# A change to a kernel

A Trainium2 kernel in Tile. Each change is traced through the code before it is run; then its result is given, and at the end why.

## The inputs

From the reference program:

~~~python
D_MODEL = 1024
BATCH = 1
SEQ = 1024
DEPTH = 1
MEM_LEN = 256
HEAD_DIM = 64
Q_BLOCK = 128
EPS = 1e-6
SB_HEADS = 8
SB_WIDTH = SB_HEADS * HEAD_DIM
DIL_CONFIG = ((128, 1), (512, 4), (2048, 16))
N_DIL_GROUPS = 3
DIL_HEADS_PER_GROUP = 4
DIL_HEADS = N_DIL_GROUPS * DIL_HEADS_PER_GROUP
DIL_WIDTH = DIL_HEADS * HEAD_DIM
DIL_OUT_WIDTH = DIL_HEADS_PER_GROUP * HEAD_DIM
DIL_STREAM_KEYS = 128
ALIBI_MAX_BIAS = 8.0
MEM_HEADS = 4
MEM_HEAD_DIM = 128
MEM_WIDTH = MEM_HEADS * MEM_HEAD_DIM
N_BRANCHES = 3
IN_WIDTH = 3 * SB_WIDTH + 3 * DIL_WIDTH + MEM_WIDTH
IN_SPLITS = (SB_WIDTH, 2 * SB_WIDTH, 3 * SB_WIDTH,
             3 * SB_WIDTH + DIL_WIDTH, 3 * SB_WIDTH + 2 * DIL_WIDTH, 3 * SB_WIDTH + 3 * DIL_WIDTH)
PEER_HEADS = 8
PEER_KEYS = 128
PEER_EXPERTS = PEER_KEYS * PEER_KEYS
PEER_TOPK = 16
PEER_QDIM = 256
PEER_HALF = PEER_QDIM // 2
PEER_CHUNK = 128
kernel_name = 'hybrid_sb_dilated_mem_peer_block'
_drawn_inputs = setup_inputs
def setup_inputs(seed: int = 0) -> dict:
    key = jax.random.key(seed)
    ks = jax.random.split(key, 24)
    D = D_MODEL
    def nrm(k, shape, scale):
        return jax.random.normal(k, shape, jnp.float32) * scale
    def gain(k, n):
        return 1.0 + 0.02 * jax.random.normal(k, (DEPTH, n), jnp.float32)
    return {
        'x': nrm(ks[0], (BATCH, SEQ, D), 1.0),
        'mem': nrm(ks[1], (BATCH, MEM_LEN, D), 1.0),
        'g_mix': gain(ks[2], D),
        'g_mem': gain(ks[3], D),
        'w_in': nrm(ks[4], (DEPTH, D, IN_WIDTH), D ** -0.5),
        'w_mem_kv': nrm(ks[5], (DEPTH, D, 2 * MEM_WIDTH), D ** -0.5),
        'g_q_dil': gain(ks[6], HEAD_DIM),
        'g_k_dil': gain(ks[7], HEAD_DIM),
        'g_q_mem': gain(ks[8], MEM_HEAD_DIM),
        'g_k_mem': gain(ks[9], MEM_HEAD_DIM),
        'w_o_sb': nrm(ks[10], (DEPTH, SB_WIDTH, D), SB_WIDTH ** -0.5),
        'w_o_dil': nrm(ks[11], (DEPTH, DIL_OUT_WIDTH, D), DIL_OUT_WIDTH ** -0.5),
        'w_o_mem': nrm(ks[12], (DEPTH, MEM_WIDTH, D), MEM_WIDTH ** -0.5),
        'w_gate': nrm(ks[13], (DEPTH, D, N_BRANCHES * D), D ** -0.5),
        'b_gate': nrm(ks[14], (DEPTH, N_BRANCHES * D), 0.02),
        'w_out': nrm(ks[15], (DEPTH, D, D), D ** -0.5),
        'g_ffn': gain(ks[16], D),
        'w_peer_q': nrm(ks[17], (DEPTH, D, PEER_HEADS * PEER_QDIM), D ** -0.5),
        'peer_subkeys': nrm(ks[18], (DEPTH, PEER_HEADS, 2, PEER_KEYS, PEER_HALF), PEER_HALF ** -0.5),
        'peer_u': nrm(ks[19], (DEPTH, PEER_EXPERTS, D), D ** -0.5),
        'peer_v': nrm(ks[20], (DEPTH, PEER_EXPERTS, D), (PEER_HEADS * PEER_TOPK) ** -0.5),
    }
def setup_inputs(seed=0):
    import zlib
    import numpy as np
    out = dict(_drawn_inputs(seed))
    spreads = {}
    factors = {'g_mix': 5.316,
     'g_mem': 8.0,
     'g_q_dil': 8.0,
     'g_k_dil': 8.0,
     'g_q_mem': 8.0,
     'g_k_mem': 8.0,
     'b_gate': 8.0,
     'g_ffn': 42.388}
    for name, (base, spread) in spreads.items():
        noise = np.random.default_rng([zlib.crc32(name.encode()), seed]).standard_normal(out[name].shape)
        drawn = base * np.exp(spread * noise) if base else spread * noise
        out[name] = __import__('jax').numpy.asarray(drawn.astype(out[name].dtype))
    for name, factor in factors.items():
        out[name] = (out[name] * factor).astype(out[name].dtype)
    return out
~~~

## The kernel

This version passes the check below. Parts that the changes do not touch are left out, as marked.

~~~python
from contextlib import ExitStack
import concourse.bass as bass
import concourse.tile as tile
from concourse import mybir
from concourse._compat import with_exitstack
F32 = mybir.dt.float32
BF = mybir.dt.bfloat16
I32 = mybir.dt.int32
U32 = mybir.dt.uint32
AF = mybir.ActivationFunctionType
OP = mybir.AluOpType
AX = mybir.AxisListType.X
PSUM = bass.MemoryType.PSUM
DRAM = bass.MemoryType.DRAM
D = 1024
T = 1024
NT = T // 128
KD = D // 128
MEM = 256
EPS = 1e-6
HUGE = 1e30
SLOPES = [2.0 ** (-8.0 * (i + 1) / 12.0) for i in range(12)]
DIL = ((1, 1), (4, 4), (16, 7))
NB_SB = 12
F32R = mybir.dt.float32r
MANUAL = dict(engines={mybir.EngineType.Activation})
VERBOSE = True
GROUPS = (2, 2, 2, 2)
DENSE = (3, 4, 5)
ND = len(DENSE)
GATES = 3
RATE = (1900,) * 6 + (3600, 3600)
BETA = 1.0
GMAX = max(GROUPS)
NMAX = GMAX * 128
QB = 8
SETS = {AF.Exp: "natural_log_exp_and_others", AF.Ln: "natural_log_exp_and_others",
        AF.Gelu: "gelu_and_others", AF.Tanh: "gelu_and_others"}
class Pipe:
    def __init__(self):
        self.items = []
    def tick(self):
        for it in list(self.items):
            f = it.pop(0)
            if f is not None:
                f()
            if not it:
                self.items.remove(it)
    def push(self, *parts):
        self.items.append(list(parts))
    def flush(self):
        while self.items:
            self.tick()
@with_exitstack
def block_kernel(ctx: ExitStack, tc: tile.TileContext, io):
    nc = tc.nc
    pool = lambda name, bufs, **kw: ctx.enter_context(tc.tile_pool(name=name, bufs=bufs, **kw))
    gat = pool("gat", 7)
    gw = pool("gw", 2)
    keep = pool("keep", 4)
    tk = pool("tk", 1)
    ps = pool("ps", 4, space=PSUM)
    pg = pool("pg", 1, space=PSUM)
    dram = pool("dram", 1, space=DRAM)
    ctx.enter_context(tc.manual_schedule(**MANUAL))
    onehot = keep.tile([96, 32], BF, bufs=1)
    iota = keep.tile([128, 128], F32, bufs=1)
    front = ctx.enter_context(ExitStack())
    pool = lambda name, bufs: front.enter_context(tc.tile_pool(name=name, bufs=bufs))
    const = pool("const", 1)
    wp = pool("wp", 5)
    big = pool("big", 4)
    act = pool("act", 1)
    kvp = pool("kvp", 1)
    tmp = pool("tmp", 2)
    small = pool("small", 2)
    TD = ND * 128
    cost = [0.0]
    table = [None]
    def bank():
        return ps.tile([128, 512], F32, name="bank")
    def mm(out, lhsT, rhs, **kw):
        n = 1
        for d in rhs.shape[1:]:
            n *= d
        cost[0] += 4 * (n / 2.4 + 2.5) * out.shape[0] / 128
        nc.tensor.matmul(out, lhsT, rhs, **kw)
    def flip(out, in_):
        cost[0] += 120
        nc.tensor.transpose(out, in_, ident)
    def actf(out, in_, f, **kw):
        s = SETS.get(f)
        if s and table[0] != s:
            nc.scalar.preload_act_table_set(s)
            table[0] = s
        nc.scalar.activation(out, in_, f, **kw)
    nc.gpsimd.iota(iota, pattern=[[1, 128]], base=0, channel_multiplier=0,
                   allow_small_or_imprecise_dtypes=True)
    dmat = const.tile([128, 128], F32)
    nc.gpsimd.iota(dmat, pattern=[[1, 4], [4, 32]], base=0, channel_multiplier=0,
                   allow_small_or_imprecise_dtypes=True)
    rows = keep.tile([128, 4], F32, bufs=1)
    rint = keep.tile([128, 2], I32, bufs=1)
    nc.gpsimd.iota(rint[:, 0:1], pattern=[[0, 1]], base=0, channel_multiplier=1)
    nc.vector.tensor_scalar(rint[:, 1:2], rint[:, 0:1], 31, None, op0=OP.bitwise_and)
    nc.vector.tensor_scalar(rint[:, 0:1], rint[:, 0:1], 5, None, op0=OP.logical_shift_right)
    nc.vector.tensor_copy(rows[:, 0:2], rint)
    nc.vector.tensor_scalar(rows[:, 1:2], rows[:, 1:2], 4.0, None, op0=OP.mult)
    nc.vector.tensor_add(rows[:, 2:3], rows[:, 0:1], rows[:, 1:2])
    nc.vector.tensor_scalar(dmat, dmat, rows[:, 2:3], None, op0=OP.subtract)
    ident = keep.tile([128, 128], F32, bufs=1)
    nc.vector.tensor_scalar(ident, dmat, 0.0, None, op0=OP.is_equal)
    diagneg = const.tile([128, 128], F32)
    nc.vector.tensor_scalar(diagneg, dmat, 0.0, -HUGE, op0=OP.is_le, op1=OP.mult)
    ntri = const.tile([128, 128], F32)
    nc.vector.tensor_scalar(ntri, dmat, 0.0, -1.0, op0=OP.is_le, op1=OP.mult)
    nones = const.tile([128, 128], F32)
    nc.vector.memset(nones, -1.0)
    ones = const.tile([128, 128], F32)
    nc.vector.memset(ones, 1.0)
    ones64 = const.tile([128, 128], F32)
    nc.vector.memset(ones64, 0.0)
    nc.vector.memset(ones64[0:64, 0:64], 1.0)
    nc.vector.memset(ones64[64:128, 64:128], 1.0)
    iota16 = iota[:, :16]
    pj = tmp.tile([96, 32], I32, name="onm")
    nc.gpsimd.iota(pj, pattern=[[-1, 32]], base=0, channel_multiplier=1)
    nc.vector.tensor_scalar(pj, pj, 31, None, op0=OP.bitwise_and)
    nc.vector.tensor_scalar(onehot, pj, 0.0, None, op0=OP.is_equal)
    gofs, gwid, gnum, o = [], [], [], 0
    for dil, nb in DIL:
        gofs.append(o)
        gwid.append(128 if dil == 1 else 32)
        gnum.append(nb + 1 if dil == 1 else min(NT, nb + GMAX))
        o += gnum[-1] * gwid[-1]
    EW = max(o, 2 * NMAX, 2 * MEM)
    gaps = const.tile([128, o], F32)
    def gap_tables():
        d32 = tmp.tile([128, 32], F32, name="on")
        nc.vector.tensor_scalar(d32, iota[:, :32], 4.0, rows[:, 1:2], op0=OP.mult, op1=OP.subtract)
        for (dil, nb), o, w, num in zip(DIL, gofs, gwid, gnum):
            diff = dmat if dil == 1 else d32
            for bd in range(num):
                c = o + (num - 1 - bd) * w
                t = gaps[:, c:c + w]
                bad = tmp.tile([128, 128], F32, name="on")[:, :w]
                b2 = tmp.tile([128, 128], F32, name="onm")[:, :w]
# ... lines 148 to 151 left out
                if dil > 4:
                    gi = small.tile([128, 32], I32, name="gi")
# ... lines 154 to 158 left out
    vecs = const.tile([128, io["vecs"].shape[1]], F32)
# ... lines 160 to 164 left out
    hb = const.tile([128, 24], F32)
    nc.vector.tensor_scalar(hb, b_gate, 0.5, None, op0=OP.mult)
    gs = const.tile([128, 2], F32)
    nc.vector.tensor_scalar(gs[:, 0:1], gq_dil, 0.125, None, op0=OP.mult)
    nc.vector.tensor_scalar(gs[:, 1:2], gq_mem, 128.0 ** -0.5, None, op0=OP.mult)
    qpad = const.tile([128, 6, NMAX], F32)
    for i in range(6):
        h0 = 64 if i % 2 == 0 else 0
        nc.vector.memset(qpad[h0:h0 + 64, i, :], 0.0)
    c_sbk = dram.tile([4, 128, T], F32, name="c_sbk")
    c_sbv = dram.tile([4, 128, NT, 128], F32, name="c_sbv")
    c_dk = dram.tile([6, 128, T], F32, name="c_dk")
    c_dv = dram.tile([2, 128, NT, 128], F32, name="c_dv")
    c_dvc = dram.tile([4, T // 4, 4, 128], F32, name="c_dvc")
    c_mem = dram.tile([128, 2048], F32, name="c_mem")
    xres = dram.tile([NT, 128, D], F32, name="xres")
    b3d = dram.tile([NT, 4, 3, 4, 8, D], BF, name="b3d")
    h2d = dram.tile([ND, 128, KD, 128], F32, name="h2d")
    seld = dram.tile([ND, 128, 3, 128], F32, name="seld")
    gd = dram.tile([TD // 32, 128, 128, 32], F32, name="gd")
    def load(out, src):
        n = 4
        for d in out.shape:
            n *= d
        cost[0] -= BETA * n / 345.0
        nc.sync.dma_start(out, src)
    def weights(src):
        w = wp.tile([128, 8, 128], F32, name="w")
        n = src.shape[1]
        load(w[:, :n], src)
        return w
    def rstd_rows(ssq, n, dim):
        ms = tmp.tile([128, NMAX], F32, name="ms", bufs=1)
        nc.vector.tensor_scalar(ms[:, :n], ssq, 1.0 / dim, EPS, op0=OP.mult, op1=OP.add)
        y = tmp.tile([128, NMAX], F32, name="rs")
        actf(y[:, :n], ms[:, :n], AF.Ln)
        actf(y[:, :n], y[:, :n], AF.Exp, scale=-0.5)
        a = tmp.tile([128, NMAX], F32, name="nwa", bufs=1)
        nc.vector.tensor_mul(a[:, :n], y[:, :n], ms[:, :n])
        nc.vector.tensor_mul(a[:, :n], a[:, :n], y[:, :n])
        nc.vector.tensor_scalar(a[:, :n], a[:, :n], -0.5, 1.5, op0=OP.mult, op1=OP.add)
        nc.vector.tensor_mul(y[:, :n], y[:, :n], a[:, :n])
        return y
    def norm_T(xT, n, gain, out):
        p = bank()
        for k in range(KD):
            sq = tmp.tile([128, NMAX], F32, name="sq")
            actf(sq[:, :n], xT[:, k, :n], AF.Square)
            mm(p[:, :n], ones, sq[:, :n], start=k == 0, stop=k == KD - 1)
        yield
        y = rstd_rows(p[:, :n], n, D)
        for k in range(KD):
            nc.vector.scalar_tensor_tensor(out[:, k, :n], xT[:, k, :n], gain[:, k:k + 1], y[:, :n],
                                           op0=OP.mult, op1=OP.mult)
        yield
    def proj_T(w, h, n, off=0):
        p = bank()
        for k in range(KD):
            mm(p[:, :n], w[:, off + k, :], h[:, k, :n], start=k == 0, stop=k == KD - 1)
        return p
    def head_norm(p, n, dim, lhs, done):
        sq = tmp.tile([128, NMAX], F32, name="sq")
        actf(sq[:, :n], p[:, :n], AF.Square)
        def part():
            q = bank()
            mm(q[:, :n], lhs, sq[:, :n], start=True, stop=True)
            done(rstd_rows(q[:, :n], n, dim))
        return part
    def proj_v(w, hT, G, v, j0):
        p = bank()
        for i in range(G):
            for k in range(KD):
                mm(p[:, i * 128:(i + 1) * 128], hT[:, k, i * 128:(i + 1) * 128], w[:, k, :],
                   start=k == 0, stop=k == KD - 1)
        actf(v[:, j0:j0 + G, :], p[:, :G * 128].rearrange("p (g c) -> p g c", g=G), AF.Copy)
    def memory_kv(pipe):
        mT = big.tile([128, 8, MEM], F32, name="big")
        load(mT, io["memT"])
        mh = big.tile([128, 8, MEM], F32, name="big")
        yield from norm_T(mT, MEM, g_mem, mh)
        kv = big.tile([128, 2048], F32, name="big")
# ... lines 246 to 249 left out
            def done(y, p=p, h=h):
                nc.vector.scalar_tensor_tensor(kTm[:, h, :], p[:, :MEM], gk_mem, y[:, :MEM],
                                               op0=OP.mult, op1=OP.mult)
# ... lines 253 to 261 left out
    def stick_breaking(pipe, hT, n0, G, oT):
        N = G * 128
        t0 = n0 * 128
        nl = n0 + G - 1
        for p in range(4):
# ... lines 267 to 269 left out
            kv = big.tile([128, 2048], F32, name="big")
            kT = kv[:, :1024]
            v = kv[:, 1024:].rearrange("p (t c) -> p t c", t=NT)
            if n0:
                load(kT[:, :t0], c_sbk[p, :, :t0])
                load(v[:, :n0], c_sbv[p, :, :n0])
            pq = proj_T(wq, hT, N)
            q0 = 2 * (p % 3)
# ... lines 278 to 282 left out
            pk = proj_T(wk, hT, N)
            actf(kT[:, t0:t0 + N], pk[:, :N], AF.Copy)
            pipe.tick()
            yield
# ... lines 287 to 292 left out
            S = tmp.tile([128, 2, NMAX], F32, name="S", bufs=1)
            box = {}
            for b in range(nl, -1, -1):
                dg = b >= n0
                c0 = (b - n0) * 128 if dg else 0
                off = c0 + 128 if dg else 0
                z = bank().rearrange("p (s n) -> p s n", s=2)
                for s in range(2):
                    mm(z[:, s, c0:N], kT[:, b * 128:(b + 1) * 128], qpad[:, q0 + s, c0:N],
                       start=s == 0, stop=False, skip_group_check=True)
                    if dg:
                        mm(z[:, s, c0:c0 + 128], ident, diagneg, start=False, stop=False,
                           skip_group_check=True)
                e = tmp.tile([128, EW], F32, name="e")[:, :2 * NMAX].rearrange("p (s n) -> p s n", s=2)
                actf(e[:, :, c0:N], z[:, :, c0:N], AF.Abs)
                actf(e[:, :, c0:N], e[:, :, c0:N], AF.Exp, scale=-1.0)
                actf(e[:, :, c0:N], e[:, :, c0:N], AF.Ln, bias=1.0)
                sp = tmp.tile([128, 2, NMAX], F32, name="sp")
                nc.vector.scalar_tensor_tensor(sp[:, :, c0:N], z[:, :, c0:N], 0.0, e[:, :, c0:N],
                                               op0=OP.max, op1=OP.add)
                def part1(b=b, c0=c0, off=off, dg=dg, z=z, e=e, sp=sp, S=S):
                    for s in range(2):
                        mm(z[:, s, c0:N], ntri, sp[:, s, c0:N], start=False, stop=False,
                           skip_group_check=True)
                        if off < N:
                            mm(z[:, s, off:N], nones, S[:, s, off:N], start=False, stop=s == 1,
                               skip_group_check=True)
                    actf(e[:, :, c0:N], z[:, :, c0:N], AF.Exp)
                    if b:
# ... lines 322 to 325 left out
                def part2(b=b, c0=c0, e=e, p=p, v=v, box=box):
                    if b == nl:
                        box["o"] = bank()
                    for s in range(2):
                        mm(box["o"][64 * s:64 * s + 64, c0:N], v[:, b, 64 * s:64 * s + 64],
                           e[:, s, c0:N], start=b == nl, stop=b == 0, skip_group_check=True)
                    if b == 0:
                        nc.vector.tensor_copy(oT[:, p, :N], box["o"][:, :N])
# ... lines 334 to 336 left out
    def dilated(pipe, hT, n0, G, oT):
        N = G * 128
        t0 = n0 * 128
        for pp in range(2):
            ks, vs, b0s = [], [], []
            for g, (dil, nb) in enumerate(DIL):
# ... lines 343 to 347 left out
                cap = min(NT, nb + GMAX)
                pool_, name = (kvp, "k0") if g == 0 else (big, "big")
                kv = pool_.tile([128, cap * 128 if g == 0 else 2048], F32, name=name)
                k = kv[:, :cap * 128]
                w0 = (n0 - b0) * 128
                if n0:
                    load(k[:, :w0], c_dk[pr, :, b0 * 128:t0])
                if g == 0:
                    v = kvp.tile([128, cap, 128], F32, name="v")
                    vn = v[:, n0 - b0:n0 - b0 + G]
                    if n0:
                        load(v[:, :n0 - b0], c_dv[pp, :, b0:n0])
                else:
                    v = kv[:, 1024:].rearrange("p (h c d) -> p h c d", h=2, c=4)
                    vn = tmp.tile([128, 2, NMAX], F32, name="sp").rearrange("p s n -> p (s n)")
                    vn = vn[:, :N].rearrange("p (g c) -> p g c", c=128)
                pq = proj_T(wq, hT, N)
                def done_q(y, pq=pq, g=g):
                    for s in range(2):
                        r = slice(64 * s, 64 * s + 64)
                        nc.vector.scalar_tensor_tensor(qpad[r, 2 * g + s, :N], pq[r, :N], gs[r, 0:1],
                                                       y[r, :N], op0=OP.mult, op1=OP.mult)
# ... lines 370 to 374 left out
                def done_k(y, pk=pk, k=k, w0=w0, pr=pr):
                    nc.vector.scalar_tensor_tensor(k[:, w0:w0 + N], pk[:, :N], gk_dil, y[:, :N],
                                                   op0=OP.mult, op1=OP.mult)
                    if n0 + G < NT:
                        nc.scalar.dma_start(c_dk[pr, :, t0:t0 + N], k[:, w0:w0 + N])
# ... lines 380 to 384 left out
                if g == 0:
                    if n0 + G < NT:
                        nc.scalar.dma_start(c_dv[pp, :, n0:n0 + G], vn)
                else:
                    dst = c_dvc[pr - 2, n0 * 32:(n0 + G) * 32].rearrange("(t a) c d -> c a t d", a=32)
                    for c in range(4):
                        nc.scalar.dma_start(dst[c], vn[32 * c:32 * c + 32])
                pipe.tick()
                yield
                ks.append(k)
                vs.append(v)
                b0s.append(b0)
            for g in (1, 2):
                left = (n0 + G - b0s[g]) * 32
                for ch in range(0, left, 128):
                    m = min(128, left - ch)
                    load(vs[g][:m, ch // 128],
                                      c_dvc[2 * g - 2 + pp, b0s[g] * 32 + ch:b0s[g] * 32 + ch + m])
            for i in range(G):
                n = n0 + i
                on = tmp.tile([128, 128], F32, name="on")
                for s in range(2):
                    j = 2 * pp + s
                    P = tmp.tile([128, EW], F32, name="e")
                    chunks, col = [], 0
                    zs = bank(), bank()
                    zc = 0
                    for g, (dil, nb) in enumerate(DIL):
                        z = zs[g > 0]
                        w = gwid[g]
                        lo = max(0, n - nb) if g == 0 else b0s[g]
                        cnt = n - lo + 1
                        if g == 0:
                            k0 = (lo - b0s[0]) * 128
                            mm(z[:, :cnt * 128], qpad[:, s, i * 128:(i + 1) * 128], ks[0][:, k0:k0 + cnt * 128],
                               start=True, stop=True)
                            zg = z[:, :cnt * 128]
                            for x in range(cnt):
# ... lines 423 to 437 left out
                    mx = small.tile([128, 4], F32, name="mx", bufs=3)
# ... lines 439 to 444 left out
                    def part0(P=P, chunks=chunks, full=full, sts=[]):
                        sts.clear()
                        for c in range(0, len(chunks), 4):
# ... lines 448 to 451 left out
                            st = tmp.tile([128, 512], F32, name="pT")
# ... lines 453 to 460 left out
                    def part1(chunks=chunks, sts=sts, mx=mx, s=s, on=on, vs=vs):
                        oo = bank()
                        last = len(chunks) - 1
                        for x, (g, ch, m, _) in enumerate(chunks):
                            st = sts[x // 4][:, x % 4 * 128:x % 4 * 128 + 128]
                            if g == 0:
                                mm(oo[:, :64], st, vs[0][:, ch, 64 * s:64 * s + 64], start=x == 0,
                                   stop=x == last, skip_group_check=True)
                            else:
                                for c in range(4):
                                    mm(oo[32 * c:32 * c + 32, :64], st[:m, 32 * c:32 * c + 32],
                                       vs[g][:m, ch, c, 64 * s:64 * s + 64], start=False, stop=x == last,
                                       skip_group_check=True)
                        nc.vector.tensor_scalar(on[:, 64 * s:64 * s + 64], oo[:, :64], mx[:, 3:4],
                                                None, op0=OP.mult)
                    def part2(on=on, i=i, pp=pp):
                        pt = bank()
                        flip(pt[:, :128], on)
                        actf(oT[:, 4 + pp, i * 128:(i + 1) * 128], pt[:, :128], AF.Copy)
                    pipe.tick()
                    pipe.push(part0, part1, *([part2] if s else []))
                    yield
    def memory_attn(pipe, hT, n0, G, oT):
        N = G * 128
        kv = big.tile([128, 2048], F32, name="big")
        load(kv, c_mem)
        kTm = kv[:, :1024].rearrange("p (h m) -> p h m", h=4)
        vm = kv[:, 1024:].rearrange("p (m c) -> p m c", m=2)
        for h in range(4):
            pq = proj_T(weights(io["w_in"][NB_SB + 18 + h]), hT, N)
            box = {}
            def done(y, pq=pq, box=box):
                q = box["q"] = tmp.tile([128, NMAX], F32, name="q")
                nc.vector.scalar_tensor_tensor(q[:, :N], pq[:, :N], gs[:, 1:2], y[:, :N],
                                               op0=OP.mult, op1=OP.mult)
            def scores(h=h, box=box):
                z = bank().rearrange("p (g m) -> p g m", g=2)
                for i in range(G):
                    mm(z[:, i, :], box["q"][:, i * 128:(i + 1) * 128], kTm[:, h, :], start=True, stop=True)
                mx = box["mx"] = small.tile([128, 8], F32, name="mxm")
                nc.vector.tensor_reduce(mx[:, 0:G], z[:, :G, :], AX, OP.max)
                nc.vector.tensor_scalar(mx[:, 2:2 + G], mx[:, 0:G], -1.0, None, op0=OP.mult)
                P = box["P"] = tmp.tile([128, EW], F32, name="e")[:, :2 * MEM].rearrange("p (i m) -> p i m", i=2)
                for i in range(G):
                    actf(P[:, i, :], z[:, i, :], AF.Exp, bias=mx[:, 2 + i:3 + i],
                         accum_out=mx[:, 4 + i:5 + i])
                nc.vector.reciprocal(mx[:, 6:6 + G], mx[:, 4:4 + G])
            def mix(h=h, box=box):
                pt = bank()
                for i in range(G):
                    for m in range(2):
                        flip(pt[:, (2 * i + m) * 128:(2 * i + m + 1) * 128],
                             box["P"][:, i, m * 128:(m + 1) * 128])
                st = tmp.tile([128, 512], F32, name="pT")
                actf(st[:, :G * 256], pt[:, :G * 256], AF.Copy)
                o = bank()
                for i in range(G):
                    for m in range(2):
                        mm(o[:, i * 128:(i + 1) * 128], st[:, (2 * i + m) * 128:(2 * i + m + 1) * 128],
                           vm[:, m, h * 128:(h + 1) * 128], start=m == 0, stop=m == 1)
                box["on"] = on = tmp.tile([128, 2, 128], F32, name="onm")
# ... lines 522 to 524 left out
            def back(h=h, box=box):
                pt = bank()
                for i in range(G):
                    flip(pt[:, i * 128:(i + 1) * 128], box["on"][:, i, :])
                actf(oT[:, 6 + h, :N], pt[:, :N], AF.Copy)
            part = head_norm(pq, N, 128, ones, done)
            pipe.tick()
            pipe.push(part, scores, mix, back)
            yield
    BR = ((0, 4), (4, 2), (6, 4))
    def gating(pipe, hT, N, oT, mT):
        for n in range(8):
            for br, (k0, nk) in enumerate(BR):
                p = proj_T(weights(io["w_gate"][br * 8 + n]), hT, N)
                t = tmp.tile([128, EW], F32, name="e")
# ... lines 540 to 542 left out
                wo = weights(io["w_o"][n][:, k0:k0 + nk])
                y = bank()
                for k in range(nk):
                    mm(y[:, :N], wo[:, k, :], oT[:, k0 + k, :N], start=k == 0, stop=k == nk - 1)
                if br == 0:
                    nc.vector.scalar_tensor_tensor(mT[:, n, :N], t[:, :N], 1.0, y[:, :N], op0=OP.add,
                                                   op1=OP.mult)
                else:
                    nc.vector.scalar_tensor_tensor(t[:, :N], t[:, :N], 1.0, y[:, :N], op0=OP.add,
                                                   op1=OP.mult)
                    nc.vector.tensor_add(mT[:, n, :N], mT[:, n, :N], t[:, :N])
                yield 1
    def out_proj(mT, n0, G, x2):
        for i in range(G):
            load(x2[:, i, :], io["x"][n0 + i])
        for c in range(8):
            w = weights(io["w_out"][c])
            p = bank()
            for i in range(G):
                for k in range(8):
                    mm(p[:, i * 128:(i + 1) * 128], mT[:, k, i * 128:(i + 1) * 128], w[:, k, :],
                       start=k == 0, stop=k == 7)
            xs = x2[:, :G, c * 128:(c + 1) * 128]
# ... lines 566 to 569 left out
    def ffn_norm(x2, n0, G, h2T):
        gffn = gw.tile([128, D], F32, name="row")
        load(gffn, bass.AP(tensor=io["g_ffn"].tensor, offset=io["g_ffn"].offset,
                                        ap=[[0, 128], [1, D]]))
        for i in range(G):
            n = n0 + i
            nc.scalar.dma_start(xres[n], x2[:, i, :])
            h2 = big.tile([128, D], F32, name="big")
            st = small.tile([128, 4], F32, name="st")
# ... lines 579 to 589 left out
            for k in range(0, 8, 4):
                pt = bank()
                for j in range(4):
                    flip(pt[:, j * 128:(j + 1) * 128], h2[:, (k + j) * 128:(k + j + 1) * 128])
                actf(h2T[:, k:k + 4, i * 128:(i + 1) * 128], pt.rearrange("p (a b) -> p a b", a=4), AF.Copy)
            if n in DENSE:
                nc.scalar.dma_start(h2d[DENSE.index(n)], h2T[:, :, i * 128:(i + 1) * 128])
            for part in range(3 if n not in DENSE else 0):
                b = gw.tile([128, D], BF, name="part")
# ... lines 599 to 605 left out
    def top16(vals, idx, data):
        nc.vector.max(vals[:, 0:8], data)
        nc.vector.max_index(idx[:, 0:8], vals[:, 0:8], data)
        nc.vector.match_replace(data, vals[:, 0:8], data, -3e38)
        nc.vector.max(vals[:, 8:16], data)
        nc.vector.max_index(idx[:, 8:16], vals[:, 8:16], data)
    def select(pipe, h2T, n0, G, out):
        N = G * 128
        subk = big.tile([128, 16, 128], F32, name="big")
        load(subk, io["subk"])
        scs = [tk.tile([128, 16, 128], F32, name=f"sc{i}") for i in range(G)]
        for hp in range(16):
            p = proj_T(weights(io["w_pq"][hp]), h2T, N)
            q = tmp.tile([128, NMAX], F32, name="q")
            actf(q[:, :N], p[:, :N], AF.Copy)
            def part(hp=hp, q=q):
                z = bank()
                for i in range(G):
                    mm(z[:, i * 128:(i + 1) * 128], q[:, i * 128:(i + 1) * 128], subk[:, hp, :],
                       start=True, stop=True)
                for i in range(G):
                    actf(scs[i][:, hp, :], z[:, i * 128:(i + 1) * 128], AF.Copy)
            pipe.tick()
            pipe.push(part)
            yield
        pipe.flush()
        side.append(topk(n0, G, scs, out))
    def topk(n0, G, scs, out):
        for i in range(G):
            s16 = tk.tile([128, 8, 2, 16], F32, name="s16")
            i16 = tk.tile([128, 8, 2, 16], U32, name="i16")
# ... lines 637 to 640 left out
            f16 = tk.tile([128, 8, 2, 16], F32, name="f16")
            nc.vector.tensor_copy(f16, i16)
            ts = tk.tile([128, 8, 16], F32, name="ts")
            pos = tk.tile([128, 8, 16], U32, name="pos")
            for h in range(8):
                cand = room[:, h % 4 * 256:h % 4 * 256 + 256].rearrange("p (a b) -> p a b", a=16)
                nc.vector.tensor_add(cand, s16[:, h, 0, :, None].to_broadcast([128, 16, 16]),
                                     s16[:, h, 1, None, :].to_broadcast([128, 16, 16]))
                top16(ts[:, h, :], pos[:, h, :], cand.rearrange("p a b -> p (a b)"))
                yield
            sel = room[:, 1024:1280].rearrange("p (a b) -> p a b", a=2)
            for half in range(2):
                ab = tk.tile([128, 8, 16], U32, name="ab")
                if half == 0:
                    nc.vector.tensor_scalar(ab, pos, 4, None, op0=OP.logical_shift_right)
                else:
                    nc.vector.tensor_scalar(ab, pos, 15, None, op0=OP.bitwise_and)
                af = room[:, 1280:1408].rearrange("p (a b) -> p a b", a=8)
                nc.vector.tensor_copy(af, ab)
                for h in range(8):
                    oh = room[:, h % 4 * 256:h % 4 * 256 + 256].rearrange("p (a b) -> p a b", a=16)
                    nc.vector.tensor_tensor(oh, af[:, h, :, None].to_broadcast([128, 16, 16]),
                                            iota16[:, None, :].to_broadcast([128, 16, 16]), OP.is_equal)
                    nc.vector.tensor_mul(oh, oh, f16[:, h, half, None, :].to_broadcast([128, 16, 16]))
                    nc.vector.tensor_reduce(sel[:, half, h * 16:(h + 1) * 16], oh, AX, OP.add)
                    if h % 2:
# ... lines 667 to 669 left out
            ge = room[:, 1536:1664].rearrange("p (a b) -> p a b", a=8)
            nc.vector.tensor_sub(ge, ts, ts[:, :, 0:1].to_broadcast([128, 8, 16]))
            actf(ge, ge, AF.Exp)
            sm = room[:, 1664:1672]
            nc.vector.tensor_reduce(sm, ge, AX, OP.add)
            nc.vector.reciprocal(sm, sm)
            nc.vector.tensor_mul(ge, ge, sm[:, :, None].to_broadcast([128, 8, 16]))
            yield
            pt = bank()
            if n0 + i in DENSE:
                flip(pt[:, 0:128], sel[:, 0, :])
                flip(pt[:, 128:256], sel[:, 1, :])
                flip(pt[:, 256:384], ge.rearrange("p a b -> p (a b)"))
                st = room[:, :384].rearrange("p (a b) -> p a b", a=3)
                actf(st, pt[:, :384].rearrange("p (a b) -> p a b", a=3), AF.Copy)
                nc.scalar.dma_start(seld[DENSE.index(n0 + i)], st)
                stored.append(n0 + i)
                yield
                continue
            flip(pt[:, 0:128], idx)
            flip(pt[:, 128:256], ge.rearrange("p a b -> p (a b)"))
            iT = keep.tile([128, 128], I32, name="iT")
            nc.vector.tensor_copy(iT, pt[:, 0:128])
            gT = keep.tile([128, 128], F32, name="gT")
            nc.vector.tensor_copy(gT, pt[:, 128:256])
            out.append((n0 + i, iT, gT))
            yield
    def phase1(gidx, n0, G, out):
        N = G * 128
        pipe = Pipe()
        xT = big.tile([128, 8, NMAX], F32, name="big")
        load(xT[:, :, :N], io["xT"][:, :, n0 * 128:n0 * 128 + N])
        hT = big.tile([128, 8, NMAX], F32, name="big")
        yield from norm_T(xT, N, g_mix, hT)
        if gidx == 0:
            yield from memory_kv(pipe)
            gap_tables()
        oT = act.tile([128, 10, NMAX], F32, name="oT")
        yield from stick_breaking(pipe, hT, n0, G, oT)
        yield from dilated(pipe, hT, n0, G, oT)
        yield from memory_attn(pipe, hT, n0, G, oT)
        mT = big.tile([128, 8, NMAX], F32, name="big")
        pipe.flush()
        yield from gating(pipe, hT, N, oT, mT)
        x2 = big.tile([128, GMAX, D], F32, name="big")
        yield from out_proj(mT, n0, G, x2)
        h2T = big.tile([128, 8, NMAX], F32, name="big")
        yield from ffn_norm(x2, n0, G, h2T)
        yield from select(pipe, h2T, n0, G, out)
    def experts(n, iT, gT):
        po = pg.tile([128, D], F32, name="po")
        row = gw.tile([128, D], F32, name="row")
        nc.sync.dma_start(row, xres[n])
        late = None
        for j in range(32):
            c, jj = divmod(j, QB)
            if jj == 0:
                b3 = gw.tile([96, D], BF, name="b3")
                nc.sync.dma_start(b3, b3d[n, c].rearrange("s q j d -> (s q j) d"))
            acts = gw.tile([128, 4], F32, name="acts")
            uvs = []
            for q in range(4):
                tok = 32 * q + j
                uv = gat.tile([128, 2 * D], F32, name="uv")
                uvs.append(uv)
                nc.gpsimd.indirect_dma_start(out=uv, out_offset=None, in_=io["uv"],
                                             in_offset=bass.IndirectOffsetOnAxis(ap=iT[:, tok:tok + 1], axis=0))
                pb = pg.tile([128, D], F32, name="pb")
                r = q * 8 + jj
                for hh in range(2):
                    nc.tensor.matmul(pb[:, hh * 512:(hh + 1) * 512], onehot[:, r:r + 1].to_broadcast([96, 128]),
                                     b3[:, hh * 512:(hh + 1) * 512], start=True, stop=True)
                nc.vector.scalar_tensor_tensor(uv[:, :D], uv[:, :D], 1.0, pb, op0=OP.mult, op1=OP.mult,
                                               accum_out=acts[:, q:q + 1])
                if late is not None and q == 0:
                    late()
                    late = None
                if q == 3:
                    ge = gw.tile([128, 4], F32, name="gel")
                    actf(ge, acts, AF.Gelu)
                    wz = gw.tile([128, 4, 32], F32, name="wz")
                    nc.vector.memset(wz, 0.0)
                    nc.vector.tensor_mul(wz[:, :, j], ge, gT.rearrange("p (q j) -> p q j", q=4)[:, :, j])
                    def late(j=j, uvs=uvs, wz=wz):
                        for hh in range(2):
                            for q in range(4):
                                nc.tensor.matmul(po[32 * q:32 * q + 32, hh * 512:(hh + 1) * 512], wz[:, q, :],
                                                 uvs[q][:, D + hh * 512:D + (hh + 1) * 512], start=j == 0,
                                                 stop=j == 31, skip_group_check=True)
                yield
        late()
        nc.vector.tensor_add(row, row, po)
        nc.scalar.dma_start(io["out"][n], row)
    def mmr(out, lhsT, rhs, **kw):
        cost[0] += rhs.shape[-1] / 2.4 + 3
        nc.tensor.matmul(out, lhsT, rhs, **kw)
    def gate_matrix():
        for i in range(ND):
            sl = tmp.tile([128, 3, 128], F32, name="pT")
            load(sl, seld[i])
            for tb in range(4):
                sg = [big.tile([128, 64, 32], F32, name="big") for _ in range(2)]
                for t4 in range(0, 32, 4):
                    p = bank()
                    for x in range(4):
                        t = tb * 32 + t4 + x
                        ab = tmp.tile([128, 2, 128], F32, name="onm")
                        nc.vector.tensor_scalar(ab[:, 0, :], iota, sl[:, 0, t:t + 1], sl[:, 2, t:t + 1],
                                                op0=OP.is_equal, op1=OP.mult)
                        nc.vector.tensor_scalar(ab[:, 1, :], iota, sl[:, 1, t:t + 1], None,
                                                op0=OP.is_equal)
                        mm(p[:, x * 128:(x + 1) * 128], ab[:, 1, :], ab[:, 0, :], start=True, stop=True)
                    pv = p.rearrange("p (t i) -> p t i", t=4)
                    for h in range(2):
                        actf(sg[h][:, :, t4:t4 + 4].rearrange("p i t -> p t i"),
                             pv[:, :, h * 64:(h + 1) * 64], AF.Copy)
                    yield
                for h in range(2):
                    nc.scalar.dma_start(gd[i * 4 + tb, :, h * 64:(h + 1) * 64, :], sg[h])
    C = 2
    def dense():
        st = ctx.enter_context(ExitStack())
        dp = st.enter_context(tc.tile_pool(name="dp", bufs=2))
        hh = dp.tile([128, KD, TD], F32R, name="hh", bufs=1)
        hl = dp.tile([128, KD, TD], F32R, name="hl", bufs=1)
        acc = dp.tile([128, ND, D], F32, name="acc", bufs=1)
        for i in range(ND):
            r = dp.tile([128, KD, 128], F32, name="ur")
            load(r, h2d[i])
            c = slice(i * 128, (i + 1) * 128)
            actf(hh[:, :, c], r, AF.Copy)
            nc.vector.tensor_sub(hl[:, :, c], r, hh[:, :, c])
            load(acc[:, i, :], xres[DENSE[i]])
        yield
        def split(src, name, bufs):
            r = dp.tile([128, D], F32, name=name + "r")
            load(r, src)
            hi = dp.tile([128, D], F32R, name=name + "h", bufs=bufs)
            lo = dp.tile([128, D], F32R, name=name + "l", bufs=bufs)
            actf(hi, r, AF.Copy)
            nc.vector.tensor_sub(lo, r, hi)
            return hi, lo
        us, vs, ws = {}, {}, {}
        gt = {}
        us[0] = split(io["uT"][0], "u", 2)
        for c in range(128 // C):
            for x in range(C):
                e = c * C + x
                if e % 4 == 0:
                    gt = dp.tile([128, TD // 32, 4, 32], F32, name="g")
                    load(gt, gd[:, :, e:e + 4, :].rearrange("b p i t -> p b i t"))
                if e + 1 < 128:
                    us[e + 1] = split(io["uT"][e + 1], "u", 2)
                vs[x] = split(io["v"][e], "v", C)
                uh, ul = us.pop(e)
                a = bank()
                for k in range(KD):
                    kc = slice(k * 128, (k + 1) * 128)
# ... lines 828 to 830 left out
                w = dp.tile([128, TD], F32, name="w")
# ... lines 832 to 834 left out
                wh = dp.tile([128, TD], F32R, name="wh", bufs=C)
                wl = dp.tile([128, TD], F32R, name="wl", bufs=C)
                actf(wh, w, AF.Copy)
                nc.vector.tensor_sub(wl, w, wh)
                ws[x] = wh, wl
                yield
            for i in range(ND):
                for half in range(2):
                    o = bank()
                    f = slice(half * 512, (half + 1) * 512)
                    for x in range(C):
                        wh, wl = (z[:, i * 128:(i + 1) * 128] for z in ws[x])
                        vh, vl = (z[:, f] for z in vs[x])
                        mmr(o, wh, vh, start=x == 0, stop=False)
                        mmr(o, wh, vl, start=False, stop=False)
                        mmr(o, wl, vh, start=False, stop=x == C - 1)
                    nc.vector.tensor_add(acc[:, i, f], acc[:, i, f], o)
                    yield
        for i in range(ND):
            nc.sync.dma_start(io["out"][DENSE[i]], acc[:, i, :])
    ready, side, stored = [], [], []
    def sides(n):
        while n and side:
            if next(side[0], 0) == 0:
                side.pop(0)
            n -= 1
    gates = gate_matrix()
    def rest():
        n0 = 0
        for g in range(len(GROUPS)):
            for stage in phase1(g, n0, GROUPS[g], ready):
                if g == GATES and stage in (1, 2):
                    while len(stored) < ND:
                        sides(1)
                    if stage == 2:
                        while next(gates, 0) != 0:
                            pass
                    else:
                        next(gates, 0)
                        next(gates, 0)
                yield
            n0 += GROUPS[g]
        front.close()
        yield from dense()
    state = {"filler": rest(), "spent": 0.0}
    def fill(nside):
        c = cost[0]
        if next(state["filler"], 0) == 0:
            state["filler"] = None
        state["spent"] += cost[0] - c + 50
        c = cost[0]
        sides(nside)
        cost[0] = c
    due = 0.0
    done = 0
    while done < NT - ND or state["filler"] is not None:
        if ready:
            n, iT, gT = ready.pop(0)
            due = state["spent"]
            for _ in experts(n, iT, gT):
                due += RATE[n]
                while state["filler"] is not None and state["spent"] < due:
                    fill(1)
            done += 1
            if VERBOSE:
                print("tile", n, "filler", state["spent"], "due", due)
        else:
            fill(4)
    if VERBOSE:
        print("filler", state["spent"])
def kernel(**inputs):
# ... lines 906 to 910 left out
    def blocks(w):
        k, n = w.shape
        return w.reshape(k // 128, 128, n // 128, 128).transpose(2, 1, 0, 3)
# ... lines 914 to 938 left out
    io = {k: nc.dram_tensor("in_" + k, v.shape, F32, kind="ExternalInput").ap() for k, v in arrays.items()}
    io["out"] = nc.dram_tensor("out", (NT, 128, D), F32, kind="ExternalOutput").ap()
# ... lines 941 to 945 left out
~~~

## The check

Each version is built for the chip and then run in the instruction-level simulator with its race detector on. The run must end, and the outputs must be finite and agree with the reference within bounds. A version can fail by a data race, a semaphore race, a deadlock, NaN or inf, wrong values, a read of memory that it has not written, or a refusal by the build. The simulator fills memory that was never written with NaN and refuses most reads of bytes that still belong to an earlier tile. Tile gives a tile its slot at its first write; tiles of one tag take their slots in the order in which the code first writes them, while other ready work may be reordered; a deadlock over slots is found when the kernel is built. The race detector takes semaphore waits and drains, with what follows from them, as order. Queue order serves between TensorE's matmuls and transposes, except in the row-tile case below; on another engine it does not order a compute instruction's write after an earlier compute instruction's read, whatever the distance. It also counts as data races, when nothing orders them, two engines on one PSUM bank and 32-partition quadrant, reads included; two matmuls from different row tiles of one tiling mode into one bank and quadrant; and two Pool instructions in which different Q7 cores both read or both write the same 16 partitions, the cores being counted from each operand's start partition. A wait on an engine's compute instruction covers its earlier compute instructions. Most reads of SBUF or PSUM bytes last written under another tensor's name are refused, padding included.

## Change 1, to the kernel above

~~~diff
--- before.py
+++ after.py
@@ -29,8 +29,9 @@
 DENSE = (3, 4, 5)
 ND = len(DENSE)
 GATES = 3
-RATE = (1900,) * 6 + (3600, 3600)
-BETA = 1.0
+PAUSE = 2
+RATE = (3600,) * 8
+BETA = 0.0
 GMAX = max(GROUPS)
 NMAX = GMAX * 128
 QB = 8
@@ -55,7 +56,7 @@
 def block_kernel(ctx: ExitStack, tc: tile.TileContext, io):
     nc = tc.nc
     pool = lambda name, bufs, **kw: ctx.enter_context(tc.tile_pool(name=name, bufs=bufs, **kw))
-    gat = pool("gat", 7)
+    gat = pool("gat", 6)
     gw = pool("gw", 2)
     keep = pool("keep", 4)
     tk = pool("tk", 1)
@@ -69,11 +70,12 @@
     pool = lambda name, bufs: front.enter_context(tc.tile_pool(name=name, bufs=bufs))
     const = pool("const", 1)
     wp = pool("wp", 5)
-    big = pool("big", 4)
+    big = pool("big", 5)
     act = pool("act", 1)
     kvp = pool("kvp", 1)
     tmp = pool("tmp", 2)
     small = pool("small", 2)
+    gm = pool("gm", 4)
     TD = ND * 128
     cost = [0.0]
     table = [None]
@@ -114,8 +116,9 @@
     nc.vector.tensor_scalar(diagneg, dmat, 0.0, -HUGE, op0=OP.is_le, op1=OP.mult)
     ntri = const.tile([128, 128], F32)
     nc.vector.tensor_scalar(ntri, dmat, 0.0, -1.0, op0=OP.is_le, op1=OP.mult)
-    nones = const.tile([128, 128], F32)
-    nc.vector.memset(nones, -1.0)
+    none = const.tile([128, 1], F32)
+    nc.vector.memset(none, -1.0)
+    nones = none.to_broadcast([128, 128])
     ones = const.tile([128, 128], F32)
     nc.vector.memset(ones, 1.0)
     ones64 = const.tile([128, 128], F32)
@@ -764,28 +767,44 @@
         cost[0] += rhs.shape[-1] / 2.4 + 3
         nc.tensor.matmul(out, lhsT, rhs, **kw)
     def gate_matrix():
+        late = None
         for i in range(ND):
-            sl = tmp.tile([128, 3, 128], F32, name="pT")
-            load(sl, seld[i])
+            yield i
+            sl = gm.tile([128, 3, 128], F32, name="sl", bufs=1)
+            nc.sync.dma_start(sl, seld[i])
+            yield i
+            yield i
             for tb in range(4):
                 sg = [big.tile([128, 64, 32], F32, name="big") for _ in range(2)]
-                for t4 in range(0, 32, 4):
-                    p = bank()
-                    for x in range(4):
+                for t4 in range(0, 32, 2):
+                    abs_ = []
+                    for x in range(2):
                         t = tb * 32 + t4 + x
-                        ab = tmp.tile([128, 2, 128], F32, name="onm")
+                        ab = gm.tile([128, 2, 128], F32, name="ab")
                         nc.vector.tensor_scalar(ab[:, 0, :], iota, sl[:, 0, t:t + 1], sl[:, 2, t:t + 1],
                                                 op0=OP.is_equal, op1=OP.mult)
                         nc.vector.tensor_scalar(ab[:, 1, :], iota, sl[:, 1, t:t + 1], None,
                                                 op0=OP.is_equal)
-                        mm(p[:, x * 128:(x + 1) * 128], ab[:, 1, :], ab[:, 0, :], start=True, stop=True)
-                    pv = p.rearrange("p (t i) -> p t i", t=4)
-                    for h in range(2):
-                        actf(sg[h][:, :, t4:t4 + 4].rearrange("p i t -> p t i"),
-                             pv[:, :, h * 64:(h + 1) * 64], AF.Copy)
-                    yield
-                for h in range(2):
-                    nc.scalar.dma_start(gd[i * 4 + tb, :, h * 64:(h + 1) * 64, :], sg[h])
+                        abs_.append(ab)
+                    if late:
+                        late()
+                    def late(abs_=abs_, sg=sg, t4=t4, i=i, tb=tb):
+                        p = bank()[:, :256]
+                        for x, ab in enumerate(abs_):
+                            mm(p[:, x * 128:(x + 1) * 128], ab[:, 1, :], ab[:, 0, :], start=True, stop=True)
+                        pv = p.rearrange("p (t i) -> p t i", t=2)
+                        for h in range(2):
+                            actf(sg[h][:, :, t4:t4 + 2].rearrange("p i t -> p t i"),
+                                 pv[:, :, h * 64:(h + 1) * 64], AF.Copy)
+                        if t4 == 30:
+                            for h in range(2):
+                                nc.scalar.dma_start(gd[i * 4 + tb, :, h * 64:(h + 1) * 64, :], sg[h])
+                    yield i
+                late()
+                late = None
+                for _ in range(PAUSE):
+                    yield i
+        yield ND
     C = 2
     def dense():
         st = ctx.enter_context(ExitStack())
@@ -860,18 +879,16 @@
             n -= 1
     gates = gate_matrix()
     def rest():
-        n0 = 0
+        n0 = built = 0
         for g in range(len(GROUPS)):
             for stage in phase1(g, n0, GROUPS[g], ready):
-                if g == GATES and stage in (1, 2):
-                    while len(stored) < ND:
+                if stage and built < ND:
+                    want = sum(n < n0 for n in DENSE)
+                    while len(stored) < want:
                         sides(1)
-                    if stage == 2:
-                        while next(gates, 0) != 0:
-                            pass
-                    else:
-                        next(gates, 0)
-                        next(gates, 0)
+                    for _ in range(999 if stage == 2 else 3 if g == GATES else 2):
+                        if built < want:
+                            built = next(gates)
                 yield
             n0 += GROUPS[g]
         front.close()
~~~

### Trace

1. The diff, hunk by hunk.
- Constants: `PAUSE = 2`, `RATE` 3600 for all tiles, `BETA = 0.0`. These alter the Python interleave of `experts` and the filler.
- `gat` bufs 7 to 6: tag `uv`, [128, 2048] F32, 8 KiB a slot.
- `big` bufs 4 to 5 (8 KiB a slot). New pool `gm`: tags `sl` (1 slot) and `ab` (4 slots).
- `nones` becomes a step-0 broadcast of `none` [128, 1], used as matmul lhsT.
- `gate_matrix`: steps of 2 tokens, matmuls and copies deferred in `late`, `sg` still on tag `big`, `bank()` on `ps`, stores to `gd`.
- `rest`: gate steps now run at every truthy stage of any group with `built < want`.

2. SBUF space, per partition. `gat` loses 8192 B, `big` gains 8192 B. `gm` adds `sl` 3·128·4 = 1536 B and `ab` 4·1024 = 4096 B. `nones` drops 512 B for a small padded `none`. Net growth is about 5 KiB. The total cannot be formed: the `vecs` width and parts of `topk` are left out. The trade of a `gat` slot and of `nones` suggests a tight budget, so a refusal stays possible but is not shown.

3. Is a broadcast lhsT legal? `mm(z[:, s, off:N], nones, S[:, s, off:N], ...)` reads partition step one row, free step 0, count 128, fp32 in SBUF. The Trainium skill does not say whether a stationary operand may have step 0. The passing code builds `onehot[:, r:r + 1].to_broadcast([96, 128])` as lhsT, in bf16, which shows the form is accepted for that dtype only. `nc.vector.memset(none, -1.0)` writes the one column read, so the values equal the old tile. Small residual risk of refusal.

4. `gat` with 6 slots. Trip j writes uv 0..3. Trip j+1, q = 0 writes a fifth, then `late()` reads the four of trip j. Peak need is 5 slots, and 6 suffice. The sixth (q = 1) comes after `late()` in trace order, and q = 2 waits only on matmuls already traced.

5. `want` per group, with `DENSE = (3, 4, 5)`: n0 = 0 gives 0, n0 = 2 gives 0, n0 = 4 gives 1, n0 = 6 gives 3. In group 2, `while len(stored) < want: sides(1)` runs `topk` of group 1, appended at the end of its `select`, until tile 3 is stored. The loop ends. `seld[0]` is thus written in trace order before `nc.sync.dma_start(sl, seld[i])`. For group 3, `stored` holds 3 entries before any step, so `seld[1]` and `seld[2]` are written too.

6. Step count. Per i: 3 yields, plus 4·(16 + 2) = 72, total 75. `gating` gives `yield 1` 48 times. Group 2 takes 2 steps each: room for 96 steps in `gating`. The yields of `out_proj` are left out; the old code tested `stage in (1, 2)`, so a 2 is yielded somewhere after, and that would drain whatever is left with `range(999)` until `built == want`. The first `yield i` with i = 1 sets `built = 1` before `seld[1]` is read, and `late` was flushed by `late(); late = None`. Group 3 takes 144 of 150 steps in `gating`, the rest right after it in `out_proj`, ending on `yield ND`. No `StopIteration`: `built < want` fails after that.

7. Tag `big`, can the slots run out? At `gating`: `xT`, `subk`, the `kv` tiles of the attention branches are dead (`pipe.flush()` precedes it). Live are `hT`, `mT`, and `sg[0]`, `sg[1]`: 4. At a `tb` change, the final `late()` traces the last copies and both `nc.scalar.dma_start(gd[...], sg[h])` before the next `sg` pair is first written, so each new write waits only for earlier-traced stores; one takes the fifth slot. `x2` is first written after `gating`, when `hT` has had its last read: `mT`, `x2`, two `sg` is 4. If the drain falls later, in `ffn_norm`: `x2`, `h2T`, `h2`, two `sg` is 5, still within bufs. The old code held the same pair with 4 slots. If an `sg` pair were left open across a group boundary it would matter; each i is complete by stage 2, so none is.

8. Tag `bank`, 4 slots. `late` takes `bank()`, writes it by 2 matmuls and reads it by 2 copies within one call. Gate steps run at `yield 1`, where no `y` bank is live. `p` in `gating` is consumed in lines left out, before or via a closure; at most one or two banks are live then. No wait on a later-traced instruction appears.

9. PSUM flags in `late`: x = 0 writes columns 0:128, x = 1 columns 128:256, each `start=True, stop=True`. The Trainium skill, PSUM — Partial Sum Buffer, states that a first matmul clears bits and not data, so x = 0's result survives. The copies read only `p[:, :256]`, all written. Only ScalarE reads the bank, after both matmuls.

10. Closure and indices. `late` binds `abs_`, `sg`, `t4`, `i`, `tb` by default. Trip t4 = 0: writes two `ab`, `late` is None. Trip t4 = 2: writes two more (4 live, bufs 4), then runs `late` of t4 = 0, filling `sg[h][:, :, 0:2]`. Trip t4 = 4 needs the slots of trip 0, read by matmuls traced in trip 2. Trip t4 = 30 runs late of 28; the call after the loop runs 30, columns 30:32, then stores. All 32 columns are written. `t` runs to 3·32 + 31 = 127; `gd` index to 11 of `TD // 32` = 12. `pv` is [128, 2, 128] and the slice [128, 2, 64] matches the `p t i` view of `sg`.

11. `sl` with one slot: the load for i + 1 waits on the Vector reads of i, all traced earlier. It is issued on the sync queue, where it can hold later loads, but those reads depend on `ab` slots freed by earlier-traced matmuls, so no cycle forms. `sl` now has its own tag and no longer holds a `pT` slot across stages.

12. Manual schedule on Activation keeps trace order there. Every wait found in steps 4 to 11 points to an earlier-traced instruction, so that order is executable. A ScalarE `gd` store reads `sg` written by ScalarE copies; Tile tracks that dependency as before.

13. New `RATE` and `BETA`: the filler runs further ahead of `experts`. `keep` has 4 slots for `iT`, `gT`. Entries come for tiles 0, 1, 2, 6, 7. The fifth, tile 7, needs tile 0's slot, whose `experts` runs as soon as it is ready and completes before the `else: fill(4)` path. `topk` of group 3 comes far later. With `BETA = 0` `spent` only grows, so each `while` ends. Tag `row` (2 slots): one held by `experts`, one for `gffn`, which is consumed in its group. If the filler ends during an `experts` call with `topk` of group 3 pending, `fill` would call `next(None)`; `dense` costs roughly 128·24·163 + 64·6·6·216 ≈ 1.0e6 against 128·3600 = 460800 per tile, and `fill(1)` runs `sides` on each of its 500 yields, so `topk` finishes first.

14. `front.close()` then `dp` reuses space; `gm` closes with `front`, and `gates` is finished by then.

15. Weighing. No certain fault was found. The possible ones are an SBUF overflow at build (step 2), a refusal of the fp32 broadcast lhsT (step 3), and a slot cycle through lines left out. The riskiest new access is the `sg` pair held on tag `big` across `gating` stages; `big = pool("big", 5)` and the `late()` after the t4 loop close it. The forecast is a pass.

Verdict before the run: it passes the check (chance of passing: 66 in 100).

### Result

The version passed the check.

## Why change 1 passed

A near version produced NaN or inf:

~~~text
NonfiniteError: seld_157 has 49152 nan elements, 100%
~~~

From that version to this one:

~~~diff
--- before.py
+++ after.py
@@ -770,4 +770,5 @@
         late = None
         for i in range(ND):
+            yield i
             sl = gm.tile([128, 3, 128], F32, name="sl", bufs=1)
             nc.sync.dma_start(sl, seld[i])
~~~

The version holds because `gate_matrix` never loads `seld[i]` before `topk` has stored it. The rule comes from the code: `rest` calls `next(gates)` while `built < want`, and only the first `want` slices of `seld` are certain to be stored at that point.

The weak place is group 2 (n0 = 4, `want` = 1). After the last `PAUSE` yield of i = 0, `built` is still 0, so the generator is advanced once more, into i = 1. The `yield i` at the head of the loop returns 1 there and stops the stepping ahead of `nc.sync.dma_start(sl, seld[i])`. That load is traced only in group 3, after `while len(stored) < want: sides(1)` has brought `stored` to 3 entries.

The near version lacks that `yield i`, so the same `next(gates)` traces the load of `seld[1]`. That slice belongs to tile 4, a tile of group 2 itself, whose `topk` has not yet been traced. The load comes first in trace order and reads unwritten DRAM, which the simulator fills with NaN. The count fits: one slice is 128·3·128 = 49152 elements, all NaN. The message names no slice; by the code `seld[1]` is the only one loaded early, since `seld[0]` and `seld[2]` are loaded after the wait on `stored` has covered them. What a chip would read there: not run.

The trace in hindsight. One claim does not hold: step 13 says that the filler runs further ahead of `experts`, but `BETA = 0.0` stops `load` from lowering `cost`, so `spent` reaches `due` sooner. That works against the higher `RATE` of tiles 0 to 2, and for tiles 6 and 7, whose `RATE` stays 3600, the filler advances less per step than before. Steps 5 and 6 decided it: "The first `yield i` with i = 1 sets `built = 1` before `seld[1]` is read" is the line that the near version lacks. The counts 75, 96 and 144 of 150 hold. Step 15 ranked the `sg` pair as riskiest and left this load unnamed. The result settles the SBUF space (step 2), the fp32 broadcast lhsT (step 3) and the slot cycle, for build and simulator only. Steps 6 and 7 (where stage 2 is yielded), 8 (live banks) and 13 (24 matmuls per expert block) rested on left-out lines; step 12's claim on `manual_schedule` was a guess.

To carry over. When a generator that emits instructions is stepped under a test on its last yielded value, run the boundary trip by hand: see what the final `next()` emits before it yields the stopping value, and whether the writer of that data is already traced.
